# A change to a kernel

A Trainium2 kernel in raw Bass. Each change is traced through the code before it is run; then its result is given, and at the end why.

## The inputs

From the reference program:

~~~python
D_MODEL = 1024
BATCH = 1
SEQ = 256
DEPTH = 1
PLE_DIM = 256
HEAD_DIM = 64
A_Q_HEADS = 8
A_KV_HEADS = 2
A_GROUP = A_Q_HEADS // A_KV_HEADS
A_WINDOW = 128
B_HEADS = 8
B_PATTERNS = ((128, 1), (512, 4), (2048, 16))
N_HEADS_TOTAL = A_Q_HEADS + B_HEADS
A_Q = A_Q_HEADS * HEAD_DIM
A_KV = A_KV_HEADS * HEAD_DIM
B_W = B_HEADS * HEAD_DIM
D_IN = A_Q + 2 * A_KV + 3 * B_W
D_MIX = A_Q + B_W
D_FF = 2816
NUM_BUCKETS = 32
MAX_DISTANCE = 2048
BLOCK = 128
EPS = 1e-6
NEG_INF = -1e30
DEPTH_2 = 2
CTX_LEN = 256
GRID_W = 64
N_HEADS = 8
N_KV_HEADS = 2
KV_GROUP = N_HEADS // N_KV_HEADS
HEAD_DIM_2 = 128
ATTN_WIDTH = N_HEADS * HEAD_DIM_2
KV_WIDTH = N_KV_HEADS * HEAD_DIM_2
ROPE_AXIS_DIM = HEAD_DIM_2 // 2
ROPE_THETA = 10000.0
Q_BLOCK = 128
HYENA_WIDTH = D_MODEL // 2
HYENA_PROJ = 3 * HYENA_WIDTH
SHORT_CONV = 3
FILTER_EMB = 33
FILTER_BANDS = (FILTER_EMB - 1) // 2
FILTER_HIDDEN = 64
FILTER_OUT_GAIN = 0.05
DECAY_TARGET = 1e-2
FAST_DECAY_PCT = 0.3
SLOW_DECAY_PCT = 1.5
def setup_inputs(seed=0):
    out = dict(first_inputs(seed))
    for name, value in second_inputs(seed + 1).items():
        if name != "x":
            out[name + "_2"] = value
    return out
def setup_inputs(seed=0):
    import zlib
    import numpy as np
    out = dict(_drawn_inputs(seed))
    spreads = {}
    factors = {'sinks': 8.0,
     'ffn2_post_g': 3.675,
     'ple_pre_g': 4.846,
     'ctx_2': 3.844,
     'b_mod_2': 4.042,
     'q_norm_2': 8.0,
     'k_norm_2': 8.0,
     'conv_b_2': 8.0,
     'filt_freq_2': 3.848}
    for name, (base, spread) in spreads.items():
        noise = np.random.default_rng([zlib.crc32(name.encode()), seed]).standard_normal(out[name].shape)
        drawn = base * np.exp(spread * noise) if base else spread * noise
        out[name] = jnp.asarray(drawn.astype(out[name].dtype))
    for name, factor in factors.items():
        out[name] = (out[name] * factor).astype(out[name].dtype)
    return out
~~~

## The kernel

This version passes the check below. Parts that the changes do not touch are left out, as marked.

~~~python
from contextlib import ExitStack
import numpy as np
import concourse.bass as bass
from concourse import mybir
F32 = mybir.dt.float32
F32R = mybir.dt.float32r
ALU = mybir.AluOpType
ACT = mybir.ActivationFunctionType
AX = mybir.AxisListType
P = 128
D = 1024
KT = D // P
TX = 256
TB = 2 * TX
DFF = 2816
FT = DFF // P
EPS = 1e-6
CH = 2048
RING = 3
AHEAD = 2
# ... lines 21 to 57 left out
    col = np.tile(np.arange(64, dtype=np.float32), TX // 64)
# ... lines 59 to 63 left out
    lin = np.linspace(0.0, 1.0, TX, dtype=np.float32)[:, None]
# ... lines 65 to 90 left out
    at, used = {}, []
# ... lines 92 to 107 left out
FIRST, TOTAL = {}, 0
for _name, _n in STAGES:
    FIRST[_name] = TOTAL
# ... lines 111 to 114 left out
OUT_BANK = ((4, 7), (5, 0))
# ... lines 116 to 125 stand in the diff
FILTER_LOADS = 16 * 11
SWAP = [p ^ 1 for p in range(32)]
HY_FIRST = (("hy", 4), ("hy", 6), ("hy", 8), ("hy", 10))
# ... lines 129 to 135 stand in the diff
X_SHARED = (3, 5, 7)
# ... lines 137 to 146 left out
LATER_RING = 4
# ... lines 148 to 169 left out
def lin(i, step, const):
    return const if i is None else i * step + const
# ... lines 172 to 185 left out
def two_blocks_kernel(nc, d):
    with ExitStack() as ctx:
        sems = {}
        def S(name):
            if name not in sems:
                sems[name] = ctx.enter_context(nc.semaphore(name))
            return sems[name]
        K = 1024
# ... lines 194 to 196 left out
        def at(name, shape, off, dt=F32):
            assert off + 4 * int(np.prod(shape[1:])) <= slab, name
            return nc.alloc_sbuf_tensor_at(name, shape, dt, offset=base + off)
        X = at("X", [P, KT, TB], 0)
# ... lines 201 to 206 left out
        AHI2, ALO2 = AHL2[:, 0, :, :], AHL2[:, 1, :, :]
# ... lines 208 to 219 left out
        A = 144 * K
# ... lines 221 to 226 left out
        LRAW = [at(f"LRAW{n}", [P, 4, TX], off * K) for n, off in enumerate((120, 124, 128, 188))]
        LACC = [at(f"LACC{n}", [P, 4, TX], off * K) for n, off in enumerate((132, 136, 140, 176, 180, 184))]
        MROW1 = at("MROW1", [P, 512], 200 * K)
        SQ1, SQ2 = at("SQ1", [P, KT, TX], A), at("SQ2", [P, KT, TB], A)
# ... lines 231 to 251 left out
        FWS = [at("FWS0", [P, 2, HW], A + 44 * K), at("FWS1", [P, 2, HW], 136 * K)]
        HBR = [at("HBR0", [1, HW], 138 * K), at("HBR1", [1, HW], 140 * K)]
        ZF = [at("ZF0", [FH + FE, P], A + 31 * K), at("ZF1", [FH + FE, P], 136 * K)]
        FW = [[at(f"FW{l}{i}", [P, FH], off + 256 * i) for i in range(3)] for l, off in enumerate((129 * K, 137 * K))]
# ... lines 256 to 261 stand in the diff
        A2HI, A2LO = at("A2HI", [P, KT, TB], A + 16 * K, F32R), at("A2LO", [P, KT, TB], A + 32 * K, F32R)
        MG = at("MG", [P, KT, TB], A)
        YF, OUTS = at("YF", [P, KT, TX], A + 16 * K), at("OUTS", [P, 2, D], A + 24 * K)
        GU = at("GU", [P, RING, 2, TX], 192 * K)
        SIL = at("SIL", [P, RING, TB], 192 * K)
# ... lines 267 to 269 left out
        RT = at("RT", [P, TB], 200 * K)
        QROOT = RT[:, TX:TX + P]
        ODD = at("ODD", [P, 2, P], 200 * K)
        PAR = at("PAR", [P, 4, P], 202 * K)
# ... lines 274 to 281 left out
        MOD = sm("MOD", [P, 2, 48, 2])
        GM = sm("GM", [P, 2, 2, 8, 2])
        HG = sm("HG", [P, 2, 8])
        SC = sm("SC", [P, 4 + 8 * 32])
        STD, RC = sm("STD", [P, 32]), sm("RC", [P, 32])
        NM, SMX, RS = sm("NM", [P, 2, 8]), sm("SMX", [P, 2, 8]), sm("RS", [P, 2, 8])
# ... lines 288 to 290 left out
        PS = ctx.enter_context(nc.psum_tensor("PS", [P, 8, 512], F32))
# ... lines 292 to 298 left out
        def over_tiles(ap, n):
            return ap.unsqueeze(1).broadcast_to([P, n, ap.shape[1]])
# ... lines 301 to 319 left out
            return [ring2(j, n)[:, t, :] for t in range(2)]
# ... lines 321 to 326 stand in the diff
            before = max(c for c in range(q) if WIN_BANK[c] == WIN_BANK[q])
# ... lines 328 to 343 left out
        def acc_ready(eng, stage, inst, m, n):
# ... lines 345 to 348 left out
            else:
                eng.wait_ge(S("pe_done"), FIRST[stage] + FT // 2)
        def stat_row(n_norm, t):
            return PS[:, STAT_BANK[n_norm], 0:P * t]
        def rms_row(n_norm):
            return RT[:, 0:TX] if n_norm in COPIED else PS[:, ROW_BANK[n_norm], 0:TX]
        def grouped(n_norm, t):
# ... lines 356 to 362 stand in the diff
                eng.wait_ge(S("mod_used"), MAIN)
            else:
                eng.wait_ge(S("pe_done"), FIRST["mix0"])
# ... lines 366 to 387 left out
        def _(sp):
            def load(i, c, src, dst, half=lambda ap, t: ap[:, t * (ap.shape[1] // 2):(t + 1) * (ap.shape[1] // 2), :]):
                if c >= RING:
                    sp.wait_ge(S("lo_done"), lin(i, 3, split_parts(c - RING)))
                if c < HALVED:
                    for part, sem in enumerate((f"raw{c}", f"raw_end{c}")):
                        ks = slice(KT // 2 * part, KT // 2 * part + KT // 2)
# ... lines 395 to 399 left out
            def cols(w, n_first, k=KT, width=2 * P):
# ... lines 401 to 531 left out
        def _(pool):
# ... lines 533 to 556 left out
            def tap_weights(layer):
                pool.wait_ge(S(("filter", "late")[layer]), FILTER_LOADS)
                for r, op in enumerate((ALU.add, ALU.subtract)):
                    pool.tensor_tensor(FWS[layer][:, r, :], FW4[layer][:, 0:HW], FW4[layer][:, HW:2 * HW], op).then_inc(S("f_w"), 1)
            def x_update(u, ks=range(KT)):
# ... lines 562 to 567 stand in the diff
                    pool.tensor_tensor(SQ2[:, k, TX:TB], X[:, k, TX:TB], RT[:, TX:TB], ALU.mult).then_inc(S("xrc"), 1)
# ... lines 569 to 571 left out
            for h in range(2):
                pool.dma_start(KS[64 - 64 * h:128 - 64 * h, :], Z[64 * h:64 * h + 64, 4, :]).then_inc(S("ks"), 16)
# ... lines 574 to 580 left out
            x_update(2)
# ... lines 582 to 587 stand in the diff
                    front = HY[:, 8:12, TX * g:TX * g + P]
                    back = HY[:, 8:12, TX * g + P:TX * g + TX][:, :, ::-1]
                    for r, op in enumerate((ALU.add, ALU.subtract)):
# ... lines 591 to 608 left out
        def _(act):
            def split_w(i, c):
                if c >= TOTAL:
                    return
                act.wait_ge(S(f"raw{c % RING}"), lin(i, 32, 32 * (c // RING + 1)))
                if c >= RING:
                    act.wait_ge(S("pe_done"), lin(i, 3, c - RING + 1))
                act.activation(WHI[:, c % RING, :], RAW[:, c % RING, :], ACT.Copy).then_inc(S("hi_done"), 1)
# ... lines 617 to 644 left out
            def norm_std(n_norm, t):
                act.wait_ge(S("n_ss"), n_norm + 1)
                if n_norm in ROW_BANK:
                    act.activation(grouped(n_norm, t), PS[:, STAT_BANK[n_norm], 0:32 * t], ACT.Sqrt, scale=1.0 / D, bias=EPSC[:, 0:1])\
                       .then_inc(S("n_std"), 1)
                else:
                    act.activation(RT[:, 0:P * t], stat_row(n_norm, t), ACT.Sqrt, scale=1.0 / D, bias=EPSC[:, 0:1])\
                       .then_inc(S("n_std"), 1)
# ... lines 653 to 655 left out
            def context_row(n_norm):
                act.wait_ge(S("n_bcc"), CTX_DONE[n_norm])
                act.activation(RT[:, TX:TB], PS[:, CTX_BANK[n_norm], 0:TX], ACT.Copy).then_inc(S("n_rtc"), 1)
# ... lines 659 to 816 left out
            def mod_tile(first, k, v):
                return MOD[:, layer, first + k, v:v + 1]
# ... lines 819 to 824 left out
            def modulated(n_norm, inst, which, shift, t, ready, squared=0):
                n = P * t
                squares(lambda k: X[:, k, 0:n], lambda k: SQ2[:, k, 0:n], ready, range(squared, KT))
                norm_std(n_norm, t)
                for k in range(KT):
                    act.wait_ge(S("xm"), KT * inst + k + 1)
                    act.activation(AHI2[:, k, 0:TX], SQ2[:, k, 0:TX], ACT.Identity, bias=mod_tile(shift, k, 0))\
                       .then_inc(S("act_hi"), 1)
                    if t == 4 and k == 1:
                        context_row(n_norm)
                if t == 4 and layer == 0:
                    ctx_modulated(inst, which, shift)
            def ctx_modulated(inst, which, shift, ks=range(KT)):
                for k in ks:
                    act.wait_ge(S("xrc"), KT * inst + k + 1)
                    act.activation(SQ2[:, k, TX:TB], SQ2[:, k, TX:TB], ACT.Identity,
                                   scale=GM[:, layer, which, k, 1:2], bias=mod_tile(shift, k, 1)).then_inc(S("xmc"), 1)
# ... lines 842 to 847 stand in the diff
            for layer in range(2):
                nt = TB if layer == 0 else TX
                y_done = 4 if layer == 0 else 6
                if layer == 0:
# ... lines 852 to 858 stand in the diff
                    act.wait_ge(S("h_ss"), 6 * layer + pair + 1)
                    act.wait_ge(S("qkv_ev"), 6 * layer + pair + 2)
                    q2 = QKV[:, 2 * pair:2 * pair + 2, 0:nt]
                    act.activation(HSQ[:, :, 0:nt], q2, ACT.Square).then_inc(S("h_sq"), 1)
                    act.activation(q2, q2, ACT.Identity, scale=par("q_norm_2", layer)).then_inc(S("h_gain"), 1)
# ... lines 864 to 872 stand in the diff
                    act.wait_ge(S("y_tr"), sum(GROUPS[:layer]) + g + 1)
                    act.activation(VTT[g][:, :, :], PS[:, 4:6, :], ACT.Copy).then_inc(S("y_vt"), 1)
                def odd_part(y):
                    act.wait_ge(S("y_inv"), 4 * layer + y + 1)
                    act.activation(ODD[:, :, :], PS[:, 6, TX:TB].rearrange("p (m n) -> p m n", m=2), ACT.Copy).then_inc(S("y_odd"), 1)
# ... lines 878 to 881 left out
                def gated_hi():
                    act.wait_ge(S("y_h"), y_done)
                    for m in range(HT):
                        act.activation(HHI[:, m, 0:nt], HY[:, 8 + m, 0:nt], ACT.Copy).then_inc(S("hh_hi"), 1)
# ... lines 886 to 911 left out
                def exps(u):
# ... lines 913 to 915 left out
                    for t in range(2):
                        src = PS[:, 2 * s + t, :] if grp == 0 else PS[:, 2 * s, TX * t:TX * t + TX]
                        n = TB if grp == 0 else TX
                        col = h * tq + 2 * grp + t
                        act.activation(PB[:, s, t, 0:n], src, ACT.Exp, scale=RC[:, col:col + 1],
                                       bias=NM[:, s, t:t + 1], accum_out=SMX[:, s, t:t + 1]).then_inc(S("b_ex"), 1)
                for q, (kind, m0) in enumerate(WIN[layer]):
                    c = FIRST[f"win{layer}"] + q
# ... lines 924 to 930 stand in the diff
                        spectrum_out(0, 2)
# ... lines 932 to 951 left out
                    act.wait_ge(S("pe_done"), c + 1)
                    if kind == "hy":
                        hyena_tiles(q, m0)
                    else:
                        act.activation(QKV[:, m0:m0 + 2, 0:win_n(layer, q)], win_out(layer, q), ACT.Copy).then_inc(S("qkv_ev"), 1)
                    if q == KEYS[layer]:
                        act.wait_ge(S("qkv_ev"), 6 * layer + 1)
                        act.activation(key_squares(layer), QKV[:, 8:10, :].rearrange("p a (b n) -> p (a b) n", n=TX), ACT.Square)\
                           .then_inc(S("h_sq"), 1)
# ... lines 961 to 967 stand in the diff
                    if u % 2 == 0 and u and u // 2 + 2 < len(units) // 2:
# ... lines 969 to 1030 left out
                if layer == 1:
                    act.activation(A2HI[:, :, TX:WIDE], MOD[:, 1, 24:32, 0:1].broadcast_to([P, KT, 2]), ACT.Copy).then_inc(S("act_hi"), 1)
# ... lines 1033 to 1035 left out
                if layer == 1:
# ... lines 1037 to 1041 left out
                        out_squares([k])
                    split_w(None, FIRST["gu1"] + AHEAD)
                    norm_std(11, 2)
                    for k in range(KT):
                        act.wait_ge(S("xm"), KT * 3 + k + 1)
                        act.activation(AHI2[:, k, 0:TX], SQ2[:, k, 0:TX], ACT.Identity, bias=mod_tile(24, k, 0)).then_inc(S("act_hi"), 1)
                        if k == 4:
                            split_w(None, FIRST["gu1"] + AHEAD + 1)
                else:
                    modulated(9, 1, 1, 24, t, updated, 4)
                inst = 2 + layer
                def silus2(i, j, c):
# ... lines 1054 to 1062 left out
                    act.wait_ge(S("pe_done"), lin(i, 3, c + 1))
                    if j >= RING:
                        act.wait_ge(S("h"), lin(i, 3, FT * inst + j - RING + 1))
# ... lines 1066 to 1077 stand in the diff
                            spectrum_out(1, ct)
# ... lines 1079 to 1081 left out
            squares(lambda k: X[:, k, 0:TX], lambda k: SQ1[:, k, :], lambda k: act.wait_ge(S("xd"), 2 * KT + k + 1))
            act.wait_ge(S("n_ss"), 13)
            act.activation(STD[:, 0:2], PS[:, 6, 0:2], ACT.Sqrt, scale=1.0 / D, bias=EPSC[:, 0:1]).then_inc(S("n_std"), 1)
# ... lines 1085 to 1090 left out
        def _(dve):
            def split_w(i, c):
                if c >= TOTAL:
                    return
                dve.wait_ge(S("hi_done"), lin(i, 3, split_parts(c)))
                dve.tensor_tensor(WLO[:, c % RING, :], RAW[:, c % RING, :], WHI[:, c % RING, :].bitcast(F32), ALU.subtract)\
                   .then_inc(S("lo_done"), 1)
# ... lines 1098 to 1109 left out
            def mod_sums(rows, layer, r):
                g, row, _ = PAR_AT["b_mod_2"]
                bias = PAR[:, g, row + 48 * layer:row + 48 * layer + 48].rearrange("p (r b c) -> p r b c", r=3, b=4)
# ... lines 1113 to 1123 left out
            def later_sums(j):
                for i in range(3 * (j - LATER_AT), 3 * (j - LATER_AT) + 3):
# ... lines 1126 to 1131 left out
                    for v, a in enumerate(later_accs(i)):
                        raw, col = LRAW[i % LATER_RING][:, :, :], SC[:, 4 + 32 * k + v:4 + 32 * k + v + 1]
# ... lines 1134 to 1189 left out
            def norm_row(n_norm, t, between=None):
                dve.wait_ge(S("n_std"), n_norm + 1)
                if n_norm in ROW_BANK:
                    dve.reciprocal(grouped_half(n_norm, 0), grouped_half(n_norm, 0)).then_inc(S("n_rt"), 1)
                    if t == 4:
                        dve.reciprocal(grouped_half(n_norm, 1), grouped_half(n_norm, 1)).then_inc(S("n_rt2"), 1)
                    if between:
                        between()
                    dve.wait_ge(S("n_bc"), ROWS_DONE[n_norm])
                    if n_norm in COPIED:
                        dve.tensor_copy(RT[:, 0:TX], PS[:, ROW_BANK[n_norm], 0:TX]).then_inc(S("n_copy"), 1)
                        dve.wait_ge(S("n_copy"), COPIED.index(n_norm) + 1)
                    return
                dve.reciprocal(RT[:, 0:P * t], RT[:, 0:P * t]).then_inc(S("n_rt"), 1)
                dve.wait_ge(S("n_rt"), n_norm + 1)
# ... lines 1205 to 1275 left out
                    dve.tensor_tensor(GU[:, j % RING, :, :], ringw(j)[:, :, 0:TX], GU[:, j % RING, :, :], ALU.add).then_inc(S("gu_sum"), 1)
# ... lines 1277 to 1429 left out
            def modulated(n_norm, inst, a_inst, which, shift, t, extra=0, between=None):
                halves = t // 2
                norm_row(n_norm, t, between)
                def low(k):
                    dve.wait_ge(S("act_hi"), KT * a_inst + extra + k + 1)
                    dve.scalar_tensor_tensor(out=ALO2[:, k, 0:TX], in0=SQ2[:, k, 0:TX], scalar=MOD[:, layer, shift + k, 0:1],
                                             in1=AHI2[:, k, 0:TX].bitcast(F32), op0=ALU.add, op1=ALU.subtract)\
                       .then_inc(S("act_lo"), 1)
                for k in range(KT):
                    dve.scalar_tensor_tensor(out=SQ2[:, k, 0:TX], in0=X[:, k, 0:TX], scalar=GM[:, layer, which, k, 0:1],
                                             in1=rms_row(n_norm), op0=ALU.mult, op1=ALU.mult).then_inc(S("xm"), 1)
                    if k >= 2:
                        low(k - 2)
                low(KT - 2)
# ... lines 1444 to 1457 stand in the diff
                def keys():
                    dve.wait_ge(S("h_krow"), layer + 1)
                    for kv in range(2):
                        dve.scalar_tensor_tensor(out=QKV[:, 8 + kv, :], in0=QKV[:, 8 + kv, :], scalar=par("k_norm_2", layer),
                                                 in1=key_bank(layer, kv), op0=ALU.mult, op1=ALU.mult).then_inc(S("h_kn"), 1)
                def turned_round(r):
# ... lines 1464 to 1471 left out
                    dve.tensor_tensor(BR[:, :, :], BR[:, :, :], over_tiles(ROPE[:, 1, :], 2), ALU.mult).then_inc(S("h_sin"), 1)
# ... lines 1473 to 1481 left out
# ... lines 1482 to 1490 stand in the diff
                        dve.wait_ge(S("hy_taps"), turn + 1)
                        dve.scalar_tensor_tensor(out=y3[:, :, 0:TX - 1], in0=u3[:, :, 1:TX],
                                                 scalar=par("conv_w_2", 36 * layer + 24 + m), in1=y3[:, :, 0:TX - 1],
                                                 op0=ALU.mult, op1=ALU.add).then_inc(S("hy_taps"), 1)
                        if m >= 8:
                            dve.wait_ge(S("hy_taps"), turn + 2)
                            dve.tensor_tensor(HY[:, m, 0:nt], HY[:, m, 0:nt], HY[:, m - 4, 0:nt], ALU.mult).then_inc(S("hy_v"), 1)
# ... lines 1498 to 1552 left out
                def maxima(u):
# ... lines 1554 to 1559 left out
                    col = h * tq + 2 * grp
                    dve.tensor_tensor(NM[:, s, 0:2], NM[:, s, 2:4], RC[:, col:col + 2], ALU.mult).then_inc(S("b_nm"), 1)
# ... lines 1562 to 1570 left out
                def attended(u):
                    grp, h = units[u]
# ... lines 1573 to 1579 stand in the diff
                            key_roots()
                        elif q == 6:
# ... lines 1582 to 1595 left out
                        elif q == 10:
                            turned_round(2)
                            keys_lo()
                            summed(2)
# ... lines 1600 to 1606 stand in the diff
                            spectra(1)
                            key_roots()
                        elif q == 8:
# ... lines 1610 to 1698 left out
                def gated_update(src, m, gate, sem):
                    for v in range(nt // TX):
                        g = slice(TX * v, TX * v + TX)
                        dve.scalar_tensor_tensor(out=X[:, m, g], in0=src[:, g], scalar=MOD[:, layer, gate + m, v:v + 1],
# ... lines 1703 to 1713 stand in the diff
                for j in range(4):
                    c = FIRST[f"out{layer}"] + j
                    split_w(None, c + AHEAD)
                    for t in range(2):
                        if j == 3 and t == 0:
                            dve.wait_ge(S("out_half"), layer + 1)
                        else:
                            dve.wait_ge(S("pe_done"), c + 1)
# ... lines 1722 to 1725 left out
                dve.wait_ge(S("xo"), xo_now)
# ... lines 1727 to 1733 stand in the diff
                    dve.tensor_copy(STD[:, 16 + 2 * j:18 + 2 * j], ringw(j)[:, :, TX])
                    dve.tensor_tensor(SIL[:, j, :].rearrange("p (t n) -> p t n", t=2), ringw(j)[:, :, 0:TX], over_tiles(RT[:, 0:TX], 2), ALU.mult)\
                       .then_inc(S("gu_sum"), 1)
# ... lines 1737 to 1739 left out
                    dve.scalar_tensor_tensor(out=HB2[:, j, 0:TX], in0=SIL[:, j, TX:TB], scalar=STD[:, 17 + 2 * j:18 + 2 * j],
                                             in1=SIL[:, j, 0:TX], op0=ALU.add, op1=ALU.mult).then_inc(S("h"), 1)
                def hidden2(i, j, c):
# ... lines 1743 to 1748 left out
                    if layer == 1 and i is None and j < UNNORMED:
                        unnormed(j)
# ... lines 1751 to 1757 stand in the diff
                    other = ring2(j, nt)[:, 1:2, :] if layer == 0 else SIL[:, j % RING:j % RING + 1, TX:TB]
                    dve.tensor_tensor(HB2[:, bass.ds(lin(i, 3, j), 1), 0:nt], SIL[:, j % RING:j % RING + 1, 0:nt], other, ALU.mult)\
# ... lines 1760 to 1765 left out
                    later_columns()
# ... lines 1767 to 1781 stand in the diff
            dve.wait_ge(S("out_tr"), 2)
            for a in range(2):
                dve.tensor_scalar(OUTS[:, 0, 512 * a:512 * a + 512], PS[:, OUT_BANK[0][a], :], STD[:, 2:3], None, ALU.mult)\
                   .then_inc(S("out_ev0"), 1)
        @block.tensor
        def _(pe):
# ... lines 1788 to 1796 left out
            def by_columns(i, c, outs, hi, lo, n, k_tiles=KT, width=2 * P, ready=None, between=None):
                chunk_ready(i, c)
                if ready:
                    one_bank = n == TX and len(outs) == 2
                    for k in range(k_tiles):
                        ready(k)
                        for t, out in enumerate(outs):
                            last = product(out, *weights(c, t, k, width), hi[:, k, 0:n], lo[:, k, 0:n],
                                           k == 0 and not (one_bank and t), k == k_tiles - 1, shared=True)
                    last.then_inc(S("pe_done"), 1)
                    return
                for t, out in enumerate(outs):
                    for k in range(k_tiles):
                        last = product(out, *weights(c, t, k, width), hi[:, k, 0:n], lo[:, k, 0:n], k == 0, k == k_tiles - 1)
                    if between and t == 0:
                        between(last)
                last.then_inc(S("pe_done"), 1)
# ... lines 1814 to 1911 left out
            def spare(bank, count):
                for _ in range(count):
                    pe.matmul(PS[:, bank, 0:TX], IDENT[:, :], ONES[:, :].unsqueeze(1).broadcast_to([P, 2, P]), start=True, stop=True)
# ... lines 1915 to 1939 left out
            def n_stat(n_norm):
                return 4 if n_norm in (8, 9, 10) else 2
            def norm_sums(n_norm, t, src, ks=range(KT)):
                for k in ks:
                    pe.wait_ge(S("n_sq"), KT * n_norm + k + 1)
                    v = t // 2
                    for g in range(4):
                        tokens = src[:, k, 0:P * t].rearrange("p (v g n) -> p g v n", v=v, g=4)[:, g, :, :]
                        out = PS[32 * g:32 * g + 32, STAT_BANK[n_norm], 0:64 * v].rearrange("p (v n) -> p v n", v=v)
# ... lines 1949 to 1956 stand in the diff
                        pe.wait_ge(S("n_rt2"), CTX_DONE[n_norm])
                    bank = CTX_BANK[n_norm] if v else ROW_BANK[n_norm]
                    for g in range(4):
                        last = pe.matmul(PS[:, bank, 64 * g:64 * g + 64], IDENT[:, 32 * g:32 * g + 1].broadcast_to([P, P]),
                                         grouped_half(n_norm, v), start=True, stop=True)
                    last.then_inc(S("n_bcc" if v else "n_bc"), 1)
# ... lines 1963 to 1965 left out
            def wait_k(sem, before):
                return lambda k: pe.wait_ge(S(sem), before + k + 1)
# ... lines 1968 to 2180 left out
            for j in range(4):
# ... lines 2182 to 2188 left out
                by_columns(None, FIRST["ple_gate"] + j, [out[:, 0, :], out[:, 1, :]], AHI1, ALO1, TX,
                           ready=wait_k("act_lo", 4 * KT) if j == 0 else None, between=norms)
# ... lines 2191 to 2197 left out
            for layer in range(2):
                nt = TB if layer == 0 else TX
                if layer == 0:
# ... lines 2201 to 2203 left out
                    spare(0, 3)
                    norm_sums(8, 4, SQ2, range(5, KT))
                    spectrum_tile(3, range(1))
# ... lines 2207 to 2219 stand in the diff
                    pe.wait_ge(S("hy_taps"), 24 * layer + 16)
                    for kv in range(2):
# ... lines 2222 to 2234 left out
                def query_sums(pair):
                    pe.wait_ge(S("h_sq"), 5 * layer + pair + 2)
                    for h in (2 * pair, 2 * pair + 1):
                        for t in range(tq):
# ... lines 2239 to 2242 left out
                            else:
                                col = TX + (h - 6) * tq + t
# ... lines 2245 to 2351 left out
                for q, (kind, m0) in enumerate(WIN[layer]):
                    c, n = FIRST[f"win{layer}"] + q, win_n(layer, q)
                    out = win_out(layer, q)
                    outs = [out[:, 0, :], out[:, 1, :]]
                    if layer == 0 and q == 1:
# ... lines 2357 to 2371 stand in the diff
                def values_turned():
# ... lines 2373 to 2407 left out
                hyena_tiles(0, (3,)).then_inc(S("pe_done"), 1)
# ... lines 2409 to 2412 left out
                hyena_tiles(1, range(2, 4)).then_inc(S("pe_done"), 1)
# ... lines 2414 to 2436 left out
                for j in range(4):
# ... lines 2438 to 2446 left out
                    by_columns(None, FIRST[f"out{layer}"] + j, out_tiles(j, nt), AHI2, ALO2, nt,
                               ready=wait_k("mg_lo", KT * layer) if j == 0 else None, between=first_tile if j == 3 else None)
# ... lines 2449 to 2455 left out
                def gained_ready(k):
                    if k == 3:
# ... lines 2458 to 2464 stand in the diff
                    if layer == 1 and i is None and j < UNNORMED:
                        if j == 0:
                            pe.wait_ge(S("xo"), 2 * KT + 6)
                        by_columns(i, c, [ringw(j)[:, t, 0:WIDE] for t in range(2)], A2HI, A2LO, WIDE, ready=gained_ready if j == 0 else None)
# ... lines 2469 to 2475 stand in the diff
                        pe.wait_ge(S("h"), lin(i, 3, FT * inst + j - RING + 1))
                    out = ring2(j, nt)
                    outs = [out[:, 0, :], out[:, 1, :]]
                    if i is None and j == 0 and layer == 0:
                        by_halves(c, outs, AHI2, ALO2, ("act_lo", 6 * KT), ("ctx_lo", KT))
                    else:
                        by_columns(i, c, outs, AHI2, ALO2, nt,
                                   ready=wait_k("act_lo", KT * (6 + 2 * layer)) if i is None and j == 0 else None)
# ... lines 2484 to 2515 left out
~~~

## The check

Each version is built for the chip and then run in the instruction-level simulator with its race detector on. The run must end, and the outputs must be finite and agree with the reference within bounds. A version can fail by a data race, a semaphore race, a deadlock, NaN or inf, wrong values, a read of memory that it has not written, or a refusal by the build. The simulator fills memory that was never written with NaN and refuses most reads of bytes that still belong to an earlier tile. The race detector takes semaphore waits and drains, with what follows from them, as order. Queue order serves between TensorE's matmuls and transposes, except in the row-tile case below; on another engine it does not order a compute instruction's write after an earlier compute instruction's read, whatever the distance. It also counts as data races, when nothing orders them, two engines on one PSUM bank and 32-partition quadrant, reads included; two matmuls from different row tiles of one tiling mode into one bank and quadrant; and two Pool instructions in which different Q7 cores both read or both write the same 16 partitions, the cores being counted from each operand's start partition. A wait on an engine's compute instruction covers its earlier compute instructions. Most reads of SBUF or PSUM bytes last written under another tensor's name are refused, padding included.

## Change 1, to the kernel above

~~~diff
--- before.py
+++ after.py
@@ -116,10 +116,11 @@
 CTX_BANK = {8: 5, 9: 7, 10: 7}
 CTX_DONE = {8: 1, 9: 2, 10: 3}
 ROWS_DONE = {n: i + 1 for i, n in enumerate(ROW_BANK)}
-COPIED = (1, 5, 11)
+COPIED = (1, 5, 10, 11)
 UNNORMED = 2
 WIDE = TX + 2
-NORMED_AT = 9 * KT + 1
+WIN_AT, GU_AT, NORMED_AT = 7 * KT, 8 * KT + 1, 9 * KT + 2
+UNROOTED = 2
 MIX_BANK = (6, 0, 6, 0)
 SCORE_BANK = (0, 3, 0, 0)
 MODC = 24
@@ -129,7 +130,7 @@
 HY_GATE = (("hy", 0), ("hy", 2))
 QUERIES = (("q", 0), ("q", 2), ("q", 4), ("q", 6))
 WIN = (HY_FIRST + (("kv", 8),) + HY_GATE + QUERIES + (("kv", 10),),
-       HY_FIRST + HY_GATE + (("kv", 8),) + QUERIES + (("kv", 10),))
+       (HY_FIRST[1], HY_FIRST[0]) + HY_FIRST[2:] + HY_GATE + (("kv", 8),) + QUERIES + (("kv", 10),))
 WIN_BANK = (0, 2, 4, 6, 0, 2, 0, 2, 0, 2, 0, 4)
 HY_TURN = [{c: n for n, c in enumerate(c for c, (kind, _) in enumerate(w) if kind == "hy")} for w in WIN]
 KEYS = (4, 6)
@@ -256,6 +257,7 @@
         FU = [at("FU0", [P, 4, P], A + 24 * K), at("FU1", [P, 4, P], 132 * K)]
         HA = [at("HA0", [P, 3, P], A + 28 * K), at("HA1", [P, 3, P], 128 * K)]
         HY = at("HY", [P, 12, TB], A + 24 * K)
+        GXHI, GXLO = (at(n, [P, KT, WIDE], A + 16 * K + 4 * KT * WIDE * i, F32R) for i, n in enumerate(("GXHI", "GXLO")))
         YS = at("YS", [P, 2, CTILES, TX], A + 32 * K)
         VTT = [at("VTT0", [P, 2, HW], 128 * K), at("VTT1", [P, 2, HW], 140 * K)]
         UD = at("UD", [P, 2, 2, HT, P], A + 24 * K)
@@ -321,6 +323,8 @@
         def win_out(layer, c):
             b = WIN_BANK[c]
             return PS[:, b:b + 2, :] if win_n(layer, c) == TB else PS[:, b, :].rearrange("p (t n) -> p t n", t=2)
+        def unrooted_out(q):
+            return PS[:, 2 - 2 * q:4 - 2 * q, :]
         def win_n(layer, c):
             return TB if layer == 0 or WIN[layer][c][0] == "kv" else TX
         def bank_free(eng, layer, q):
@@ -356,7 +360,7 @@
             a = TX if n_norm in COPIED else 0
             return RT[:, a:a + 32 * t]
         def grouped_half(n_norm, v):
-            a = TX if n_norm in COPIED else 64 * v
+            a = (TX if n_norm in COPIED else 0) + 64 * v
             return RT[:, a:a + 64]
         def filter_tables(eng, layer):
             if layer == 0:
@@ -562,6 +566,10 @@
                 for k in ks:
                     pool.wait_ge(S("xt"), KT * u + k + 1)
                     pool.tensor_tensor(X[:, k, 0:TX], X[:, k, 0:TX], TU[:, k, :], ALU.add).then_inc(S("xu"), 1)
+            def x_over_rms():
+                pool.wait_ge(S("n_copy"), COPIED.index(10) + 1)
+                for k in range(KT):
+                    pool.tensor_tensor(SQ2[:, k, 0:TX], X[:, k, 0:TX], RT[:, 0:TX], ALU.mult).then_inc(S("xrc"), 1)
             def ctx_over_rms(inst):
                 pool.wait_ge(S("n_rtc"), inst + 1)
                 for k in range(KT):
@@ -582,6 +590,8 @@
             add_squares(3, 6)
             x_update(3, [k for k in range(KT) if k not in X_SHARED])
             for layer in range(2):
+                if layer == 1:
+                    x_over_rms()
                 ctx_over_rms(2 * layer)
                 pool.wait_ge(S("hy_v"), HT * (layer + 1))
                 for g in range(GROUPS[layer]):
@@ -842,6 +852,9 @@
                     if k > ks[0]:
                         ctx_hi(inst, k - 1)
                 ctx_hi(inst, ks[-1])
+            def x_hi(k):
+                act.wait_ge(S("xmc"), 2 * KT + k + 1)
+                act.activation(AHI2[:, k, 0:TX], SQ2[:, k, 0:TX], ACT.Copy).then_inc(S("ctx_hi"), 1)
             def ctx_hi(inst, k):
                 act.wait_ge(S("xmc"), KT * inst + k + 1)
                 act.activation(AHI2[:, k, TX:TB], SQ2[:, k, TX:TB], ACT.Copy).then_inc(S("ctx_hi"), 1)
@@ -852,7 +865,25 @@
                     modulated(8, 0, 0, 0, 4, lambda k: (embedding_added(k), act.wait_ge(S("c_ev"), 4)))
                 else:
                     root_table()
-                    modulated(10, 2, 0, 0, 4, lambda k: act.wait_ge(S("xd"), 2 * (k + 1)))
+                    for k in range(KT):
+                        act.wait_ge(S("xd"), 2 * (k + 1))
+                        if k == 0:
+                            act.activation(GXHI[:, :, TX:WIDE], MOD[:, 1, 0:8, 0:1].broadcast_to([P, KT, 2]), ACT.Copy)\
+                               .then_inc(S("act_hi"), 1)
+                        act.activation(GXHI[:, k, 0:TX], X[:, k, 0:TX], ACT.Identity, scale=GM[:, 1, 0, k, 0:1]).then_inc(S("act_hi"), 1)
+                        act.activation(SQ2[:, k, :], X[:, k, :], ACT.Square).then_inc(S("n_sq"), 1)
+                    split_w(None, FIRST["win1"] + AHEAD)
+                    norm_std(10, 4)
+                    for k in range(KT):
+                        act.wait_ge(S("xrc"), 2 * KT + k + 1)
+                        act.activation(SQ2[:, k, 0:TX], SQ2[:, k, 0:TX], ACT.Identity, scale=GM[:, 1, 0, k, 0:1], bias=mod_tile(0, k, 0))\
+                           .then_inc(S("xmc"), 1)
+                        if k:
+                            x_hi(k - 1)
+                        if k == 4:
+                            split_w(None, FIRST["win1"] + AHEAD + 1)
+                    x_hi(KT - 1)
+                    context_row(10)
                 def query_pair(pair):
                     if pair == 0 and layer == 0:
                         act.wait_ge(S("h_kn"), 2)
@@ -864,9 +895,17 @@
                 def hyena_tiles(q, m0):
                     if layer == 0 and m0 < HT:
                         act.wait_ge(S("y_tr"), 2)
+                    src = win_out(layer, q)
+                    if layer == 1 and q < UNROOTED:
+                        src = SIL[:, q, :].rearrange("p (t n) -> p t n", t=2)
+                        act.wait_ge(S("gu_sum"), 2 * FT + q + 1)
+                        for t in range(2):
+                            col = 20 + 2 * q + t
+                            act.activation(src[:, t, :], src[:, t, :], ACT.Identity, bias=STD[:, col:col + 1]).then_inc(S("gu_lo"), 1)
+                        act.wait_ge(S("gu_lo"), 2 * FT + 2 * q + 2)
                     for t in range(2):
                         m = m0 + t
-                        act.activation(HY[:, m, 0:nt], win_out(layer, q)[:, t, :], ACT.Identity,
+                        act.activation(HY[:, m, 0:nt], src[:, t, :], ACT.Identity,
                                        scale=par("conv_w_2", 36 * layer + 12 + m), bias=par("conv_b_2", 12 * layer + m))\
                            .then_inc(S("hy_mid"), 1)
                 def turned_out(g):
@@ -924,7 +963,8 @@
                     if layer == 1 and q == 11:
                         early_roots()
                         queries_hi(1)
-                    split_w(None, c + AHEAD)
+                    if layer == 0 or q >= UNROOTED:
+                        split_w(None, c + AHEAD)
                     if q == 9 and layer == 0 or q == 10 and layer == 1:
                         keys_hi()
                     if layer == 0 and q == 0:
@@ -961,7 +1001,7 @@
                     if kind == "q":
                         query_pair(m0 // 2)
                     if layer == 1 and q in (1, 2):
-                        ctx_modulated(2, 0, 0, range(4 * q - 4, 4 * q))
+                        ctx_modulated(3, 0, 0, range(4 * q - 4, 4 * q))
                 for u, (grp, h) in enumerate(units):
                     if u and u + 1 < len(units):
                         exps(u + 1)
@@ -1066,12 +1106,12 @@
                     if layer == 0:
                         act.activation(SIL[:, j % RING, 0:nt], ring2(j, nt)[:, 0, :], ACT.Silu).then_inc(S("sil"), 1)
                     elif unnormed:
-                        act.wait_ge(S("gu_sum"), 2 * FT + j + 1)
+                        act.wait_ge(S("gu_sum"), 2 * FT + UNROOTED + j + 1)
                         act.activation(SIL[:, j, 0:TX], SIL[:, j, 0:TX], ACT.Silu, bias=STD[:, 16 + 2 * j:17 + 2 * j]).then_inc(S("sil"), 1)
                     else:
                         act.activation(SIL[:, j % RING, :].rearrange("p (t n) -> p t n", t=2), ringw(j)[:, :, TX:TB], ACT.Copy)\
                            .then_inc(S("gu_lo"), 1)
-                        act.wait_ge(S("gu_sum"), lin(i, 3, 2 * FT + j + 1))
+                        act.wait_ge(S("gu_sum"), lin(i, 3, 2 * FT + UNROOTED + j + 1))
                         act.activation(SIL[:, j % RING, 0:TX], SIL[:, j % RING, 0:TX], ACT.Silu).then_inc(S("sil"), 1)
                     if layer == 0 and i is None and j < 3:
                         for ct in ((0, 1), (2,), (3,))[j]:
@@ -1444,14 +1484,26 @@
                 low(KT - 1)
                 if halves == 2 and layer == 0:
                     ctx_low(inst)
-            def ctx_low(inst, ks=range(KT)):
+            def ctx_low(inst, ks=range(KT), cols=slice(TX, TB)):
                 for k in ks:
                     dve.wait_ge(S("ctx_hi"), KT * inst + k + 1)
-                    dve.tensor_tensor(ALO2[:, k, TX:TB], SQ2[:, k, TX:TB], AHI2[:, k, TX:TB].bitcast(F32), ALU.subtract)\
+                    dve.tensor_tensor(ALO2[:, k, cols], SQ2[:, k, cols], AHI2[:, k, cols].bitcast(F32), ALU.subtract)\
                        .then_inc(S("ctx_lo"), 1)
             for layer in range(2):
                 nt = TB if layer == 0 else TX
-                modulated(8 + 2 * layer, 2 * layer, 5 + 2 * layer, 0, 0, 4)
+                def unrooted(q):
+                    dve.wait_ge(S("pe_done"), FIRST["win1"] + q + 1)
+                    dve.tensor_copy(STD[:, 20 + 2 * q:22 + 2 * q], unrooted_out(q)[:, :, TX])
+                    dve.tensor_tensor(SIL[:, q, :].rearrange("p (t n) -> p t n", t=2), unrooted_out(q)[:, :, 0:TX], over_tiles(RT[:, 0:TX], 2),
+                                      ALU.mult).then_inc(S("gu_sum"), 1)
+                if layer == 0:
+                    modulated(8, 0, 5, 0, 0, 4)
+                else:
+                    norm_row(10, 4, lambda: split_w(None, FIRST["win1"] + AHEAD))
+                    ctx_low(2, range(4), slice(0, TX))
+                    unrooted(0)
+                    ctx_low(2, range(4, KT), slice(0, TX))
+                    split_w(None, FIRST["win1"] + AHEAD + 1)
                 def key_roots():
                     dve.wait_ge(S("h_std"), 3 * layer + 1)
                     dve.reciprocal(key_root(layer), key_root(layer)).then_inc(S("h_kr"), 1)
@@ -1482,9 +1534,10 @@
                 def tapped(q, m0):
                     n = HY_TURN[layer][q]
                     dve.wait_ge(S("hy_mid"), 12 * layer + 2 * n + 2)
+                    src = SIL[:, q, :].rearrange("p (t n) -> p t n", t=2) if layer == 1 and q < UNROOTED else win_out(layer, q)
                     for t in range(2):
                         m, turn = m0 + t, 24 * layer + 4 * n + 2 * t
-                        u3 = win_out(layer, q)[:, t, :].rearrange("p (g n) -> p g n", n=TX)
+                        u3 = src[:, t, :].rearrange("p (g n) -> p g n", n=TX)
                         y3 = HY[:, m, 0:nt].rearrange("p (g n) -> p g n", n=TX)
                         dve.scalar_tensor_tensor(out=y3[:, :, 1:TX], in0=u3[:, :, 0:TX - 1], scalar=par("conv_w_2", 36 * layer + m),
                                                  in1=y3[:, :, 1:TX], op0=ALU.mult, op1=ALU.add).then_inc(S("hy_taps"), 1)
@@ -1573,7 +1626,9 @@
                     dve.wait_ge(S("b_pv"), u0 + u + 1)
                     dve.tensor_copy(QKV[:, h, TX * grp:TX * grp + TX], PS[:, 6 + u % 2, 0:TX]).then_inc(S("b_o"), 1)
                 for q, (kind, m0) in enumerate(WIN[layer]):
-                    if q != 11:
+                    if layer == 1 and q == 1:
+                        unrooted(1)
+                    if q != 11 and (layer == 0 or q >= UNROOTED):
                         split_w(None, FIRST[f"win{layer}"] + q + AHEAD)
                     if layer == 0:
                         if q == 5:
@@ -1600,7 +1655,7 @@
                             convolved(3)
                     else:
                         if q in (1, 2):
-                            ctx_low(2, range(4 * q - 4, 4 * q))
+                            ctx_low(3, range(4 * q - 4, 4 * q))
                         elif q == 6:
                             spectra(0)
                         elif q == 7:
@@ -1703,11 +1758,11 @@
                                                  in1=X[:, m, g], op0=ALU.mult, op1=ALU.add).then_inc(S(sem), 1)
                 def gained_low(ks):
                     if ks[0] == 0:
-                        dve.wait_ge(S("act_hi"), 8 * KT + 1)
+                        dve.wait_ge(S("act_hi"), GU_AT + 1)
                         dve.tensor_tensor(A2LO[:, :, TX:WIDE], MOD[:, 1, 24:32, 0:1].broadcast_to([P, KT, 2]),
                                           A2HI[:, :, TX:WIDE].bitcast(F32), ALU.subtract).then_inc(S("act_lo"), 1)
                     for k in ks:
-                        dve.wait_ge(S("act_hi"), 8 * KT + 1 + k + 1)
+                        dve.wait_ge(S("act_hi"), GU_AT + 1 + k + 1)
                         dve.scalar_tensor_tensor(out=A2LO[:, k, 0:TX], in0=X[:, k, 0:TX], scalar=GM[:, 1, 1, k, 0:1],
                                                  in1=A2HI[:, k, 0:TX].bitcast(F32), op0=ALU.mult, op1=ALU.subtract)\
                            .then_inc(S("act_lo"), 1)
@@ -1727,7 +1782,7 @@
                 if layer == 0:
                     modulated(9, 1, 6, 1, 24, 4)
                 else:
-                    modulated(11, 3, 9, 1, 24, 2, extra=1, between=lambda: split_w(None, FIRST["gu1"] + AHEAD))
+                    modulated(11, 3, 9, 1, 24, 2, extra=2, between=lambda: split_w(None, FIRST["gu1"] + AHEAD))
                 inst = 2 + layer
                 def unnormed(j):
                     dve.wait_ge(S("pe_done"), FIRST["gu1"] + j + 1)
@@ -1751,7 +1806,7 @@
                         return
                     split_w(i, c + AHEAD)
                     if layer == 1:
-                        dve.wait_ge(S("gu_lo"), lin(i, 3, 2 * FT + j + 1 - UNNORMED))
+                        dve.wait_ge(S("gu_lo"), lin(i, 3, 2 * FT + 2 * UNROOTED + j + 1 - UNNORMED))
                         both = SIL[:, j % RING, :].rearrange("p (t n) -> p t n", t=2)
                         dve.tensor_tensor(both, ringw(j)[:, :, 0:TX], both, ALU.add).then_inc(S("gu_sum"), 1)
                     dve.wait_ge(S("sil"), lin(i, 3, FT * inst + j + 1))
@@ -1767,15 +1822,27 @@
                 else:
                     steps(dve, f"gu{layer}", hidden2, tail=1)
                 down(f"dn{layer}", inst, HB2, SHI2, SLO2, nt)
+                def scaled_low(k):
+                    if k == 0:
+                        dve.wait_ge(S("act_hi"), WIN_AT + 1)
+                        dve.tensor_tensor(GXLO[:, :, TX:WIDE], MOD[:, 1, 0:8, 0:1].broadcast_to([P, KT, 2]),
+                                          GXHI[:, :, TX:WIDE].bitcast(F32), ALU.subtract).then_inc(S("act_lo"), 1)
+                    dve.wait_ge(S("act_hi"), WIN_AT + 1 + k + 1)
+                    dve.scalar_tensor_tensor(out=GXLO[:, k, 0:TX], in0=X[:, k, 0:TX], scalar=GM[:, 1, 0, k, 0:1],
+                                             in1=GXHI[:, k, 0:TX].bitcast(F32), op0=ALU.mult, op1=ALU.subtract).then_inc(S("act_lo"), 1)
                 for m in range(KT):
                     acc_ready(dve, f"dn{layer}", inst, m, nt)
                     gated_update(acc(m, nt), m, 40, "xd")
+                    if layer == 0 and m:
+                        scaled_low(m - 1)
                     if layer == 1 and m % 2:
                         for k in (m - 1, m):
                             dve.wait_ge(S("xd"), 2 * KT + k + 1)
                             dve.tensor_scalar(YF[:, k, :], X[:, k, 0:TX], par("norm_final_2", k), None, ALU.mult).then_inc(S("yf"), 1)
                     if layer == 0 and m == 1:
                         split_w(None, FIRST["win1"] + AHEAD - 1)
+                if layer == 0:
+                    scaled_low(KT - 1)
             dve.wait_ge(S("n_std"), 13)
             dve.reciprocal(STD[:, 2:4], STD[:, 0:2]).then_inc(S("n_rt"), 1)
             dve.wait_ge(S("n_rt"), 13)
@@ -1949,8 +2016,8 @@
                         last = pe.matmul(out, ONES[:, 0:32], tokens, start=k == 0, stop=k == KT - 1)
                     if k == KT - 1:
                         last.then_inc(S("n_ss"), 1)
-            def norm_rows(n_norm):
-                for v in range(n_stat(n_norm) // 2):
+            def norm_rows(n_norm, vs=None):
+                for v in vs or range(n_stat(n_norm) // 2):
                     if v == 0:
                         pe.wait_ge(S("n_rt"), n_norm + 1)
                     else:
@@ -2207,13 +2274,13 @@
                     norm_rows(8)
                     spectrum_tile(3, range(1, 2))
                 else:
-                    norm_sums(10, 4, SQ2, range(6, KT - 1))
-                    pe.wait_ge(S("xd"), 4)
-                    spare(1, 2)
-                    norm_sums(10, 4, SQ2, range(KT - 1, KT))
-                    spare(1, 2)
-                    norm_rows(10)
-                    spare(1, 2)
+                    pe.wait_ge(S("xd"), 8)
+                def scaled_ready(k):
+                    if k == 3:
+                        norm_sums(10, 4, SQ2, range(6, KT))
+                    if k == 6:
+                        norm_rows(10, [0])
+                    pe.wait_ge(S("act_lo"), WIN_AT + 1 + k + 1)
                 tq = nt // P
                 def key_sums():
                     pe.wait_ge(S("h_sq"), 5 * layer + 1)
@@ -2357,15 +2424,22 @@
                         pe.wait_ge(S("s_ev"), 4)
                     if 4 <= q <= 10:
                         bank_free(pe, layer, q)
+                    if layer == 1 and q == 4:
+                        pe.wait_ge(S("gu_sum"), 2 * FT + UNROOTED)
                     if q == 11:
                         pe.wait_ge(S("y_mul"), (24, 36)[layer])
                         pe.wait_ge(S("h_kn"), 2 * layer + 2)
                     if layer == 1 and q == KEYS[1]:
-                        pe.wait_ge(S("ctx_lo"), 3 * KT)
+                        pe.wait_ge(S("ctx_lo"), 4 * KT)
                     if q == 0 and layer == 0:
                         by_halves(c, outs, AHI2, ALO2, ("act_lo", 5 * KT), ("ctx_lo", 0))
-                    elif q == 0:
-                        by_columns(None, c, outs, AHI2, ALO2, n, ready=wait_k("act_lo", KT * (5 + 2 * layer)))
+                    elif layer == 1 and q < UNROOTED:
+                        outs = [unrooted_out(q)[:, t, 0:WIDE] for t in range(2)]
+                        by_columns(None, c, outs, GXHI, GXLO, WIDE, ready=scaled_ready if q == 0 else None)
+                        if q == 0:
+                            norm_rows(10, [1])
+                    elif layer == 1 and q == UNROOTED:
+                        by_columns(None, c, outs, AHI2, ALO2, n, ready=wait_k("ctx_lo", 2 * KT))
                     else:
                         by_columns(None, c, outs, AHI2, ALO2, n, between=lambda last: within(q))
                     behind(q)
@@ -2458,7 +2532,7 @@
                         norm_sums(11, 2, SQ2, range(4, KT))
                     if k == 5:
                         norm_rows(11)
-                    pe.wait_ge(S("act_lo"), 8 * KT + 1 + k + 1)
+                    pe.wait_ge(S("act_lo"), GU_AT + 1 + k + 1)
                 def gate_up2(i, j, c):
                     if layer == 0 and i is None and j == 2:
                         pe.wait_ge(S("s_ev"), 6)
@@ -2469,7 +2543,7 @@
                         return
                     if layer == 1:
                         if j >= RING:
-                            pe.wait_ge(S("gu_sum"), lin(i, 3, 2 * FT + j - RING + 1))
+                            pe.wait_ge(S("gu_sum"), lin(i, 3, 2 * FT + UNROOTED + j - RING + 1))
                         by_pairs(i, c, ringw(j), AHL2, ready=wait_k("act_lo", NORMED_AT) if i is None and j == UNNORMED else None)
                         return
                     if j >= RING:
~~~

### Trace

1. The hunks, in order.
- Constants: `COPIED` gains 10, `WIN_AT, GU_AT, NORMED_AT` = 56, 65, 74, `UNROOTED` = 2.
- `WIN[1]` swaps its first two chunks: `("hy", 6)`, then `("hy", 4)`.
- New `GXHI`, `GXLO`, `[P, 8, 258]` F32R at `A + 16K`.
- `unrooted_out(q)`: banks 2–3 for q=0, banks 0–1 for q=1.
- `grouped_half` adds `64 * v` for copied norms.
- Pool: `x_over_rms` (`n_copy`, `xrc`) in layer 1.
- ACT: `x_hi`, a new layer-1 opening (`act_hi`, `n_sq`, `xmc`, `ctx_hi`), a bias on `SIL` (`gu_lo`), moved `split_w`, instance 2→3, `gu_sum` +2.
- DVE: `ctx_low(cols)`, `unrooted` (`STD[:, 20:24]`, `SIL`, `gu_sum`), `tapped` from `SIL`, `scaled_low` (`act_lo`), renumbered waits.
- PE: `norm_rows(vs)`, `scaled_ready`, chunks 0–1 from `GXHI`/`GXLO`, renumbered waits; the `spare(1, 2)` calls go and `xd` 4 becomes 8.

2. Bytes. Each GX tensor holds 4·8·258 = 8256 B. `GXHI` covers A+16384..24640, `GXLO` A+24640..32896. `HY` starts at A+24576 with 2048 B per tile, so tiles 0–3 end at A+32768 and tile 4 begins with the last 128 B of `GXLO` (k=7). Can `HY[:, 4]` be written while PE reads `GXLO`? With the swap, q=0 writes tiles 6–7 (A+36864 upward, clear of GX). Tile 4 is written at q=1, after `act.wait_ge(S("pe_done"), c + 1)` for the last chunk that reads GX. The swap closes it. `SQ2` ends at A+16384, touching nothing.

3. `act_hi`/`act_lo`. Before layer 1 both stand at 7·8 = 56, as the old `a_inst` 7 gives. The `TX:WIDE` copy is 57, tile k is 58+k, ending at 65 = `GU_AT`. `scaled_low` waits 57, then `WIN_AT + 1 + k + 1` = 58+k; `scaled_ready` waits the same on `act_lo`. The `A2HI` column is 66, tiles 67..74 = `NORMED_AT`. `low(k)` with `a_inst` 9, `extra=2` waits 75+k. Consistent.

4. `xm`. The old layer-1 opening on DVE was `modulated(10, 2, 7, 0, 0, 4)`, whose loop has eight `.then_inc(S("xm"), 1)`. The new branch runs `norm_row`, `ctx_low`, `unrooted` and `split_w`, none of which raises `xm`; Pool's replacement raises `xrc`, ACT's raises `xmc`. ACT's `modulated` waits `KT * inst + k + 1` with inst 0 for norm 8 (1..8) and inst 1 for norm 9 (9..16), so `xm` counts from 0 at norm 8 and is 16 after layer 0. In the old code norm 10 took it to 24 and norm 11 to 32. Now norm 11, `modulated(11, 3, 9, ...)`, takes it from 16 to 24.

5. Does the waiter follow? The ACT line for norm 11, `act.wait_ge(S("xm"), KT * 3 + k + 1)`, lies in the printed kernel text between the hunk ending at 967 and the one starting at 1066, and no hunk alters it. At k=0 it waits for 25. DVE issues the `xm` writes for k=0,1,2 (values 17, 18, 19), then `low(0)` waits `act_hi` ≥ 75. `act_hi` 75 is the `AHI2[:, 0, 0:TX]` activation behind the wait for 25. ACT holds at `xm` = 19 < 25, DVE holds at `act_hi` = 74 < 75. Another increment of `xm` in omitted lines would have shifted the old waits 1..32, which the four `modulated` calls meet exactly. The cycle is certain once the run gets there, so what remains is whether anything fails earlier.

6. `xrc`, `xmc`, `ctx_hi`, `ctx_lo`. Each is 16 after layer 0 (instances 0, 1). `x_over_rms` gives `xrc` 17..24, as ACT waits `2 * KT + k + 1`; `ctx_over_rms(2)` gives 25..32, as `ctx_modulated(3, ...)` waits. `xmc`, `ctx_hi` and `ctx_lo` run the same 17..24 for token columns and 25..32 for context columns; PE waits 17+k at q=2 and 32 at q=6. `ctx_over_rms(2)` still waits `n_rtc` ≥ 3, met by `context_row(10)`. All meet.

7. `RT` for norm 10. `grouped` is `RT[:, 256:384]`; the halves are 256:320 and 320:384. PE reads half 0 after `n_rt`, half 1 after `n_rt2`. DVE copies the row into `RT[:, 0:256]` after `n_bc`; `n_copy` is `COPIED.index(10) + 1` = 3 for Pool, and norm 11 moves to 4 through the same index. `context_row(10)` overwrites `RT[:, 256:512]` after `n_bcc` ≥ 3, which follows PE's reads of both halves. Ordered.

8. `SQ2[:, k, 0:TX]` chain. PE reads the squares, `n_ss` → `n_std` → `n_rt` → `n_bc` → `n_copy` → Pool's overwrite. ACT rewrites after `xrc`, `x_hi` reads after `xmc`, DVE reads after `ctx_hi`. Each link is a semaphore.

9. Order around chunk 0. PE at k=3 needs `n_sq` for tiles 6, 7, which ACT gives after `xd` 14, 16; DVE raises `xd` for m before `scaled_low(m - 1)`, whose `act_hi` wait needs only `xd` ≥ 2m. At k=6 PE needs `n_rt`: ACT first runs `split_w` for win1+2, waiting `pe_done` ≥ `FIRST["win1"]`, already met. DVE reaches the reciprocal after `scaled_low(7)`, which needs nothing from PE. ACT's `split_w` for win1+3 needs chunk 0 done, which needs only `act_lo` 65. No cycle here.

10. PSUM. Chunk 0 writes banks 2–3 after `xd` ≥ 8 (m = 0..3 read out). The `acc` bank map, `ROW_BANK`, `STAT_BANK` and `bank_free` are left out. `norm_rows(10, [1])` writes bank 7, which ACT reads late; chunk 3 writes bank 6. DVE alone reads the unrooted banks, after `pe_done`. Chunk 4 returns to bank 0 behind `gu_sum` ≥ 44+2 = 46, raised by `unrooted(1)`; chunk 5 takes bank 2 after it, and 46 covers `unrooted(0)`. Each output is 258 columns in its own bank, and `one_bank` is false since n ≠ `TX`.

11. `SIL` and `STD`. `unrooted(q)` raises `gu_sum` to 45, 46; ACT waits `2 * FT + q + 1`, which also covers the earlier `STD` copy on DVE. `gu_lo` reaches 46, 48, and ACT waits on its own count before reading `src`. `tapped` reads `SIL` after `hy_mid`. Later waits add 2 to `gu_sum` and 4 to `gu_lo`, matching. The first `GXHI` write follows `xd` ≥ 2 only; earlier readers of those bytes (`A2HI` range, `down` buffers) are in omitted lines.

12. Weighing. The printed lines of the layer-1 opening close on counts and order; a race on banks 2–3 or on the GX bytes would come earlier but rests on omitted lines. The unchanged `xm` wait of 25 against a count that stalls at 19 holds on every schedule, with ACT and DVE waiting on each other at norm 11. The run is expected to end in a deadlock.

Verdict before the run: it deadlocks (chance of passing: 4 in 100).

### Result

The version deadlocked.

~~~text
DeadlockException: Deadlock detected!
simulate(): machine quiescent with 57 timeline(s) still parked — deadlock:
  core 0 I-15487: parked on SemWait { wait: SyncWait { sync_type: semaphore, id: 228, ant_name: Some("act_lo"), wait_mode: sem_ge_imm, wait_value: Some(75), wait_reg: None }, receive_overhead_ns: 29 }
  core 0 I-15508:
~~~

## Trying a fix

Steps 4 and 5 hold this fault. The parked wait for `act_lo` at 75 fits PE's `NORMED_AT` wait, fed by `low(0)` of norm 11; the message is cut after I-15508. The repair must base ACT's `xm` wait on the 16 increments left after layer 0.

~~~diff
--- before.py
+++ after.py
@@ -1084,5 +1084,5 @@
                     norm_std(11, 2)
                     for k in range(KT):
-                        act.wait_ge(S("xm"), KT * 3 + k + 1)
+                        act.wait_ge(S("xm"), KT * 2 + k + 1)
                         act.activation(AHI2[:, k, 0:TX], SQ2[:, k, 0:TX], ACT.Identity, bias=mod_tile(24, k, 0)).then_inc(S("act_hi"), 1)
                         if k == 4:
~~~

ACT now waits for `xm` 17 to 24, which DVE raises tile by tile in norm 11, so `act_hi` 75 and then `act_lo` 75 follow. Each wait still covers exactly the write of its own tile. The remaining risk is a second fault that the deadlock hid: a stale count of `gu_sum` or `gu_lo` in the later steps, or a left-out wait on `xm`. The printed counts agree, so a pass is likely. Chance of passing: 86 in 100.

The patched version passed the check.

The pass confirms the `xm` count: with the wait at 17 to 24 the run ends, and neither a stale `gu_sum` or `gu_lo` count nor another hidden fault showed. The patched version was not run on a chip. The patch cures the fault: each wait still covers the write of the `SQ2` tile that ACT reads. It adds no order beyond that and gives up no part of the change. The printed code shows no other place to mend.

## Why change 1 failed

The rule comes from the code: a wait for at least a count must be high enough to cover the write it guards, and its value must be reached by increments that do not themselves depend on the waiter getting past it. Before the change, the eight `xm` increments of norm 10 made `KT * 3` the right base for norm 11. A chip would hang too (not run): the Trainium skill, "Debugging Trainium Hangs", lists unsatisfiable semaphore waits as a cause of hangs.

The trace in hindsight. Steps 4 and 5 decided it, and both hold. Step 3's count of `act_lo` (74 = `NORMED_AT`) fits the parked wait as well. In step 9 the words "needs only `act_lo` 65" are too strong: chunk 0 also waits inside `scaled_ready` for `n_sq` and `n_rt`, as the same step says earlier. No cycle comes of those waits.

Steps 10 and 11 rested on left-out lines (the `acc` bank map, `bank_free`, earlier readers of the GX bytes). The patched version passed with these parts of the change as they were, so the race detector found no race on banks 2–3 or on `GXHI`/`GXLO`; that settles those doubts for the check only.

To carry over. When a change adds, moves, deletes or replaces increments of a cumulative semaphore, list every later wait on that semaphore on every engine, including lines the diff does not touch, and recount their values.
